# A change to a kernel

A Trainium2 kernel in Tile for eight cores. Each change is traced through the code before it is run; then its result is given, and at the end why.

## The reference

~~~python
import jax, jax.numpy as jnp
from jax import lax
import numpy as np
D_MODEL = 1024
BATCH = 1
SEQ = 1024
DEPTH = 1
D_MIX = D_MODEL
D_A = D_MIX // 2
D_B = D_MIX - D_A
HEAD_DIM = 64
N_GROUPS_A = D_A // HEAD_DIM
N_GROUPS_B = D_B // HEAD_DIM
K_SHORT = 3
K_CONFORMER = 31
K_FFN = 3
D_FF = 2816
D_IN = 3 * D_A + 2 * D_B
RMS_EPS = 1e-6
LN_EPS = 1e-5
kernel_name = "hybrid_shortconv_conformer_convffn_block"
def rmsnorm(x, g):
    xf = x.astype(jnp.float32)
    y = xf * lax.rsqrt(jnp.mean(xf * xf, axis=-1, keepdims=True) + RMS_EPS)
    return (y * g.astype(jnp.float32)).astype(x.dtype)
def layernorm(x, g, b):
    xf = x.astype(jnp.float32)
    mu = jnp.mean(xf, axis=-1, keepdims=True)
    var = jnp.mean(jnp.square(xf - mu), axis=-1, keepdims=True)
    y = (xf - mu) * lax.rsqrt(var + LN_EPS)
    return (y * g.astype(jnp.float32) + b.astype(jnp.float32)).astype(x.dtype)
def dwconv(x, w):
    k, c = w.shape
    rhs = w[:, None, :].astype(x.dtype)
    return lax.conv_general_dilated(
        x, rhs, window_strides=(1,), padding=[(k // 2, k // 2)],
        dimension_numbers=("NWC", "WIO", "NWC"), feature_group_count=c)
def setup_float32(seed: int = 0) -> dict:
    key = jax.random.key(0)
    ks = jax.random.split(key, 16)
    f32 = jnp.float32
    def nrm(k, shape, scale):
        return jax.random.normal(k, shape, f32) * scale
    return {
        "x": jax.random.normal(ks[0], (BATCH, SEQ, D_MODEL), f32),
        "norm_mix_g": 1.0 + nrm(ks[1], (DEPTH, D_MODEL), 0.05),
        "w_in": nrm(ks[2], (DEPTH, D_MODEL, D_IN), D_MODEL ** -0.5),
        "conv_a_w": nrm(ks[3], (DEPTH, K_SHORT, D_A), K_SHORT ** -0.5),
        "conv_b_w": nrm(ks[4], (DEPTH, K_CONFORMER, D_B), K_CONFORMER ** -0.5),
        "conv_b_b": nrm(ks[5], (DEPTH, D_B), 0.02),
        "ln_b_g": 1.0 + nrm(ks[6], (DEPTH, D_B), 0.05),
        "ln_b_b": nrm(ks[7], (DEPTH, D_B), 0.02),
        "w_out": nrm(ks[8], (DEPTH, D_MIX, D_MODEL), D_MIX ** -0.5),
        "norm_ffn_g": 1.0 + nrm(ks[9], (DEPTH, D_MODEL), 0.05),
        "w_gate": nrm(ks[10], (DEPTH, D_MODEL, D_FF), D_MODEL ** -0.5),
        "w_up": nrm(ks[11], (DEPTH, D_MODEL, D_FF), D_MODEL ** -0.5),
        "conv_ffn_w": nrm(ks[12], (DEPTH, K_FFN, D_FF), K_FFN ** -0.5),
        "w_down": nrm(ks[13], (DEPTH, D_FF, D_MODEL), D_FF ** -0.5),
        "norm_final_g": 1.0 + nrm(ks[14], (D_MODEL,), 0.05),
    }
def reference_float32(x, norm_mix_g, w_in, conv_a_w, conv_b_w, conv_b_b, ln_b_g, ln_b_b,
              w_out, norm_ffn_g, w_gate, w_up, conv_ffn_w, w_down, norm_final_g):
    for l in range(DEPTH):
        h = rmsnorm(x, norm_mix_g[l])
        z = jnp.einsum("bsd,de->bse", h, w_in[l])
        a_h, a_bg, a_cg, b_val, b_gate = jnp.split(
            z, [D_A, 2 * D_A, 3 * D_A, 3 * D_A + D_B], axis=-1)
        y_a = a_bg * dwconv(a_cg * a_h, conv_a_w[l])
        u = b_val * jax.nn.sigmoid(b_gate)
        u = dwconv(u, conv_b_w[l]) + conv_b_b[l].astype(u.dtype)
        y_b = jax.nn.silu(layernorm(u, ln_b_g[l], ln_b_b[l]))
        y = jnp.concatenate([y_a, y_b], axis=-1)
        x = x + jnp.einsum("bse,ed->bsd", y, w_out[l])
        h = rmsnorm(x, norm_ffn_g[l])
        g = dwconv(jnp.einsum("bsd,df->bsf", h, w_gate[l]), conv_ffn_w[l])
        v = jnp.einsum("bsd,df->bsf", h, w_up[l])
        x = x + jnp.einsum("bsf,fd->bsd", jax.nn.silu(g) * v, w_down[l])
    return rmsnorm(x, norm_final_g)
_drawn_inputs = setup_float32
def setup_float32(seed=0):
    import zlib
    import numpy as np
    out = dict(_drawn_inputs(seed))
    spreads = {}
    factors = {'conv_b_b': 4.19, 'ln_b_b': 7.642}
    for name, (base, spread) in spreads.items():
        noise = np.random.default_rng([zlib.crc32(name.encode()), seed]).standard_normal(out[name].shape)
        drawn = base * np.exp(spread * noise) if base else spread * noise
        out[name] = __import__('jax').numpy.asarray(drawn.astype(out[name].dtype))
    for name, factor in factors.items():
        out[name] = (out[name] * factor).astype(out[name].dtype)
    return out
def setup_inputs():
    return {k: jnp.asarray(v).astype(jnp.bfloat16) for k, v in setup_float32(0).items()}
def reference(**inputs):
    out = reference_float32(**{k: v.astype(jnp.float32) for k, v in inputs.items()})
    return jax.tree.map(lambda v: v.astype(jnp.bfloat16), out)
~~~

## The kernel

This version passes the check below.

~~~python
import numpy as np
import concourse.bass as bass
from concourse import mybir
from concourse.libnrt import (
    TRN2_NUM_CORES_PER_NODE as NODE,
    PhysicalAddress,
    get_dma_mask_from_physical,
    logical_to_physical_core_id,
)
from concourse.kernels.custom_comms.operand import DstId, remote_transfer
BF = mybir.dt.bfloat16
F32 = mybir.dt.float32
F32R = mybir.dt.float32r
ACT = mybir.ActivationFunctionType
ALU = mybir.AluOpType
S, D, DFF = 1024, 1024, 2816
HALO = 16
NT = 288
XP = 96
NB = 130
NF = 11
KD = D // 128
DQ = D // 4
NS = 6
NRAW = 4
def input_shard_spec():
    return {
        "conv_a_w": (None, None, "hbm"),
        "conv_b_w": (None, None, "hbm"),
        "conv_b_b": (None, "hbm"),
        "w_gate": (None, None, "hbm"),
        "w_up": (None, None, "hbm"),
        "conv_ffn_w": (None, None, "hbm"),
        "w_down": (None, "hbm", None),
    }
def _phys(arm, r):
    lg = arm.logical - arm.logical % 8 + r
    return logical_to_physical_core_id(lg, arm.node_id_4 & 1, trn_type="TRN2")
def _split_engines(src, dsts, per):
    taken, masks = 0, []
    for d in dsts:
        free = get_dma_mask_from_physical(src, d) & ~taken
        mine = [e for e in range(16) if free >> e & 1][:per]
        assert len(mine) == per
        m = sum(1 << e for e in mine)
        taken |= m
        masks.append(m)
    return masks
def kernel(tc, ins, outs):
    nc = tc.nc
    out = outs[0]
    PE, V, A, G, SP = nc.tensor, nc.vector, nc.scalar, nc.gpsimd, nc.sync
    ET = mybir.EngineType
    I = {k: v for k, v in ins.items()}
    with (
        tc.tile_pool(name="cst", bufs=1) as cst,
        tc.tile_pool(name="wts", bufs=1) as wts,
        tc.tile_pool(name="act", bufs=1) as act,
        tc.tile_pool(name="wrk", bufs=3) as wrk,
        tc.tile_pool(name="wrk2", bufs=2) as wrk2,
        tc.psum_pool(name="psb", bufs=8) as psb,
        tc.manual_schedule(engines={ET.SP, ET.PE, ET.Pool}),
    ):
        front = tc.manual_schedule(engines={ET.DVE, ET.Activation})
        front.__enter__()
        def bank(shape, dt=F32):
            return psb.tile(shape, dt, name="bank", tag="bank")
        xt = [act.tile([XP, D], BF, name=f"xt{j}", tag=f"xt{j}") for j in range(3)]
        xo = act.tile([65, 2, D], BF, name="xo")
        wi = {s: wts.tile([128, KD, 256], BF, name=f"wi{s}") for s in range(4)}
        wi[4] = act.tile([128, KD, 260], BF, name="wi4", tag="wi4")[:, :, 0:256]
        wo = wts.tile([128, 8, D], BF, name="wo")
        FC = [(0, 2), (2, 4), (4, 6), (6, 8), (8, 11)]
        wg = [wts.tile([128, KD, (b - a) * 128], BF, name=f"wg{a}") for a, b in FC]
        wu = [wts.tile([128, KD, (b - a) * 128], BF, name=f"wu{a}") for a, b in FC]
        wd = [wts.tile([128, (b - a), D], BF, name=f"wd{a}") for a, b in FC]
        NVB = 41
        vrG = cst.tile([8, 128], BF, name="vrG")
        vrA = cst.tile([8, 128], BF, name="vrA")
        vrB = cst.tile([NVB, 128], BF, name="vrB")
        cw = cst.tile([32, 256], BF, name="cw")
        gfin = cst.tile([128, DQ], BF, name="gfin")
        gf = cst.tile([128, KD], BF, name="gf")
        mask = cst.tile([128, NB], F32, name="mask")
        edge = np.zeros((128, 2), dtype="float32")
        edge[:, 1] = 1.0
        edge_d = nc.inline_tensor(edge, name="edge")
        A.preload_act_table_set("silu_and_others")
        wz = cst.tile([128, 512], BF, name="wz")
        V.memset(wz[:], 0.0)
        V.memset(xt[0][0:HALO, :], 0.0)
        idf = cst.tile([128, 128], F32, name="idf")
        G.memset(cw[:].bitcast(F32), 0.0)
        G.memset(idf[:], 1.0)
        G.affine_select(out=idf[:], in_=idf[:], pattern=[[-1, 128]], compare_op=ALU.is_equal,
                        fill=0.0, base=0, channel_multiplier=1)
        G.memset(xt[2][64:XP, :].bitcast(F32), 0.0)
        G.dma_start(out=cw[0:31, :], in_=I["conv_b_w"][0])
        G.memset(xo[0:1, 0, :].bitcast(F32), 0.0)
        G.memset(xo[64:65, 1, :].bitcast(F32), 0.0)
        G.dma_start(out=vrA[0:6, :], in_=I["conv_a_w"][0].rearrange("t (o n) -> (t o) n", n=128))
        G.dma_start(out=vrA[6:8, :], in_=I["conv_b_b"][0].rearrange("(o n) -> o n", n=128))
        G.dma_start(out=gf[:], in_=I["norm_ffn_g"][0].rearrange("(p k) -> p k", k=KD))
        idb = cst.tile([128, 128], BF, name="idb")
        V.tensor_copy(idb[:], idf[:])
        onf = cst.tile([128, 128], F32R, name="onf")
        V.memset(onf[:].bitcast(F32), 1.0)
        onb = cst.tile([128, 128], BF, name="onb")
        V.memset(onb[:], 1.0)
        onl = cst.tile([128, 128], BF, name="onl")
        V.memset(onl[:], 1.0 / 512)
        nhalf = cst.tile([128, 4], F32, name="nhalf")
        V.memset(nhalf[:], -0.5)
        V.memset(mask[:], 1.0)
        eps = cst.tile([128, 1], F32, name="eps")
        V.memset(eps[:], 1e-6)
        m32 = cst.tile([128, 32], F32, name="m32")
        V.tensor_reduce(m32[:], idf[:].rearrange("p (j c) -> p c j", c=32), mybir.AxisListType.X, ALU.add)
        w_in = I["w_in"][0].rearrange("(k p) (s h c) -> s h p k c", p=128, s=5, h=2)
        w_out = I["w_out"][0].rearrange("(b j p) d -> b p j d", b=4, p=128)
        x = I["x"][0]
        SEG_H, SEG_BG, SEG_CG, SEG_V, SEG_G = range(5)
        def rows(vec):
            return vec.rearrange("(o n) -> o n", n=128)
        def rows2(mat):
            return mat.rearrange("t (o n) -> (t o) n", n=128)
        for arm in tc.SwitchCoreId([ET.SP], n=NODE):
            r = arm.logical % 8
            q, h = r // 2, r % 2
            def load_x(j):
                lo = 256 * q - HALO + XP * j
                a, b = max(lo, 0), min(lo + XP, S)
                SP.dma_start(out=xt[j][a - lo:b - lo, :], in_=x[a:b, :])
            load_x(1)
            SP.dma_start(out=vrG[:], in_=rows(I["norm_mix_g"][0]))
            load_x(0)
            load_x(2)
            for k in range(0, KD, 4):
                SP.dma_start(out=wi[SEG_G][:, k:k + 4, :], in_=w_in[SEG_G, h][:, k:k + 4, :])
            SP.dma_start(out=wi[SEG_V][:], in_=w_in[SEG_V, h])
            for s in (SEG_H, SEG_CG, SEG_BG):
                SP.dma_start(out=wi[s][:], in_=w_in[s, h])
        LD = []
        def load_wo(b):
            LD.append(SP.dma_start(out=wo[:, 2 * b:2 * b + 2, :], in_=w_out[b]))
        load_wo(2)
        load_wo(3)
        for arm in tc.SwitchCoreId([ET.SP], n=NODE):
            r = arm.logical % 8
            b0 = 128 * r - 1
            for a in range(2):
                lo = b0 + 65 * a
                c, d = max(lo, 0), min(lo + 65, S)
                SP.dma_start(out=xo[c - lo:d - lo, a, :], in_=x[c:d, :])
            for n, t, c in ((0, 0, r > 0), (1, NB - 1, r < 7)):
                SP.dma_start(out=mask[:, t:t + 1], in_=edge_d[:, int(c):int(c) + 1])
        offB = {"lg": 0, "lb": 4, "cf0": 8, "cf1": 8 + NF, "cf2": 8 + 2 * NF}
        SP.dma_start(out=vrB[0:4, :], in_=rows(I["ln_b_g"][0]))
        SP.dma_start(out=vrB[4:8, :], in_=rows(I["ln_b_b"][0]))
        SP.dma_start(out=vrB[8:41, :], in_=rows2(I["conv_ffn_w"][0]))
        wgs = I["w_gate"][0].rearrange("(p k) c -> p k c", p=128)
        wus = I["w_up"][0].rearrange("(p k) c -> p k c", p=128)
        wds = I["w_down"][0].rearrange("(f p) d -> p f d", p=128)
        load_wo(0)
        load_wo(1)
        for c, (a, b) in enumerate(FC):
            LD.append(SP.dma_start(out=wg[c][:], in_=wgs[:, :, a * 128:b * 128]))
            LD.append(SP.dma_start(out=wu[c][:], in_=wus[:, :, a * 128:b * 128]))
        for c, (a, b) in enumerate(FC):
            LD.append(SP.dma_start(out=wd[c][:], in_=wds[:, a:b, :]))
        for s in range(4):
            SP.dma_start(out=gfin[32 * s:32 * s + 32, :],
                         in_=I["norm_final_g"][DQ * s:DQ * s + DQ].partition_broadcast(32))
        def after(later, earlier, why):
            tc.add_manual_dep(later.ins, earlier.ins.name,
                              mybir.DependencyInfo(mybir.DependencyClass.Sync, mybir.DependencyReason.DATA),
                              reason=why)
        def ordered(later, earlier, why):
            tc.add_manual_dep(later.ins, earlier.ins.name,
                              mybir.DependencyInfo(mybir.DependencyClass.NoSync, mybir.DependencyReason.DATA),
                              reason=why)
        mark = cst.tile([1, 4], F32, name="mark")
        def loads_after_send(n, i):
            after(LD[n], G.memset(mark[:, i:i + 1], 0.0), "the exchange goes first")
        CV = act.tile([128, 4, NB], BF, name="CV")
        YA = act.tile([128, 4, NB], BF, name="YA")
        HP = act.tile([128, KD, NB], BF, name="HP")
        DR = act.tile([128, 4, DQ], BF, name="DR")
        res = [act.tile([128, 8, DQ], BF, name=f"res{p}") for p in range(4)]
        own_mark = act.tile([128, 4, 16], BF, name="own_mark")
        with tc.collective(replica_groups=[list(range(8))],
                           shared_outs=[CV[:], YA[:], HP[:], DR[:], *(t[:] for t in res), own_mark[:]], sems=12) as cc:
            s_cv, s_ya, s_h = cc.sems[:3]
            s_d, s_f, s_sent = cc.sems[3:7], cc.sems[7:11], cc.sems[11]
            def warm(n, cols):
                pz = bank([128, cols])
                for _ in range(n):
                    PE.matmul(pz[:], wz[:, 0:128], wz[:, 0:cols], start=True, stop=True, skip_group_check=True)
            warm(4, 512)
            warm(1, 416)
            def columns(src, n, name, copy=V.tensor_copy):
                pv = bank([128, n], BF)
                PE.transpose(pv[:], src[:], idb[:n, :n])
                v = cst.tile([128, n], F32, name=name)
                copy(v[:], pv[:])
                return v
            xT = act.tile([128, KD, NT], BF, name="xT", tag="xT")
            ssq = act.tile([XP, 3], F32, name="ssq")
            junk = act.tile([128, D], BF, name="junk", tag="junk")
            vG = columns(vrG, 8, "vG")
            def x_tile(n, j):
                pt = bank([128, KD, XP], BF)
                for k in range(KD):
                    PE.transpose(pt[:, k, :], xt[j][:, k * 128:(k + 1) * 128], idb[:XP, :XP])
                for k in range(0, KD, 4):
                    V.tensor_tensor(xT[:, k:k + 4, XP * j:XP * (j + 1)], pt[:, k:k + 4, :],
                                    vG[:, k:k + 4].unsqueeze(2).to_broadcast([128, 4, XP]), ALU.mult)
                A.activation(junk[:XP, :], xt[j][:], ACT.Square, accum_out=ssq[:, n:n + 1])
            ms = act.tile([XP, 3], F32, name="ms")
            rs = act.tile([XP, 3], F32, name="rs")
            def x_rstd(a, b):
                G.tensor_scalar(ms[:, a:b], ssq[:, a:b], 1.0 / D, 1e-6, ALU.mult, ALU.add)
                G.tensor_tensor(rs[:, a:b], ms[:, a:b], nhalf[:XP, a:b], ALU.pow)
            def proj(seg, i, lo=0, hi=NT, mid=None, at=3, p=None, xs=None, ks=range(KD)):
                p = p or bank([128, NT])
                for k in ks:
                    PE.matmul(p[:, lo:hi], wi[seg][:, k, 128 * i:128 * (i + 1)],
                              xs[:, k, lo - 14:hi - 14] if xs else xT[:, k, lo:hi],
                              start=(k == 0), stop=(k == KD - 1), skip_group_check=True)
                    if mid and k == at:
                        mid()
                return p
            XT2 = 2 * XP
            x_tile(0, 1)
            x_tile(1, 0)
            x_rstd(0, 2)
            warm(1, 440)
            x_tile(2, 2)
            x_rstd(2, 3)
            pw = bank([128, 8, 8])
            for g in range(8):
                for s in range(4):
                    PE.matmul(pw[32 * s:32 * s + 32, g, :], cw[:, 32 * g:32 * g + 32],
                              idb[0:32, s:s + 29:4], start=True, stop=True,
                              tile_position=(0, 32 * s), skip_group_check=True)
            R = act.tile([128, NT], F32, name="R")
            dgs = {j: act.tile([XP, XP], F32R, name=f"dgx{j}") for j in range(3)}
            def x_diag(n, j):
                A.activation(dgs[j][:], idf[:XP, :XP], ACT.Copy, scale=rs[:, n:n + 1])
            x_diag(0, 1)
            x_diag(1, 0)
            wst = cst.tile([128, 64], F32, name="wst")
            A.copy(wst[:], pw[:].rearrange("p g k -> p (g k)"))
            x_diag(2, 2)
            pg0 = proj(SEG_G, 0, 0, XT2, ks=range(4))
            pg1 = proj(SEG_G, 1, 0, XT2, ks=range(4))
            proj(SEG_G, 0, 0, XT2, p=pg0, ks=range(4, KD))
            proj(SEG_G, 1, 0, XT2, p=pg1, ks=range(4, KD))
            pr = bank([128, XT2])
            for j in (1, 0):
                PE.matmul(pr[:, XP * j:XP * (j + 1)], onf[:XP, :], dgs[j][:], start=True, stop=True)
            V.tensor_copy(R[:, :XT2], pr[:])
            proj(SEG_G, 0, XT2, NT, p=pg0)
            proj(SEG_G, 1, XT2, NT, p=pg1)
            pr = bank([128, XP])
            PE.matmul(pr[:], onf[:XP, :], dgs[2][:], start=True, stop=True)
            W4 = cst.tile([128, 64, 32], BF, name="W4")
            def taps(i):
                G.tensor_tensor(W4[:, 32 * i:32 * i + 32, :],
                                wst[:, 32 * i:32 * i + 32].unsqueeze(2).to_broadcast([128, 32, 32]),
                                m32[:].unsqueeze(1).to_broadcast([128, 32, 32]), ALU.mult)
            taps(0)
            NW = 286
            u4 = act.tile([128, 8, NW], BF, name="u4", tag="u4")
            Yt = act.tile([128, 4, 258], BF, name="Yt")
            R2 = act.tile([128, NT], F32, name="R2")
            U = [act.tile([128, NT + 4], BF, name=f"u{i}") for i in range(2)]
            gts = [act.tile([128, NT], BF, name=f"gt{i}") for i in range(2)]
            def gate_in(i, pg, a, b):
                V.tensor_tensor(gts[i][:, a:b], pg[:, a:b], R[:, a:b], ALU.mult)
            def gate(i):
                th = wrk2.tile([128, NT], BF, name="th")
                A.activation(th[:], gts[i][:], ACT.Tanh, scale=0.5)
                return th
            def half_gate(th):
                w = wrk2.tile([128, NT], F32, name="w")
                V.scalar_tensor_tensor(w[:], th[:], 1.0, R[:], ALU.add, ALU.mult)
                return w
            def gated(i, w, pv_):
                V.scalar_tensor_tensor(U[i][:, :NT], pv_[:], 0.5, w[:], ALU.mult, ALU.mult)
            def replicate(i):
                for g in range(4):
                    pu = bank([128, NW])
                    for s in range(4):
                        PE.matmul(pu[32 * s:32 * s + 32, :], idb[:, 32 * g:32 * g + 32], U[i][:, s:s + NW],
                                  start=True, stop=True, tile_position=(0, 32 * s), skip_group_check=True)
                    if g % 2 == 0:
                        A.copy(u4[:, 4 * i + g, :], pu[:])
                    else:
                        V.tensor_copy(u4[:, 4 * i + g, :], pu[:])
            def conv_b(i, vA):
                pc = bank([128, 258])
                for k in range(8):
                    for g in range(4):
                        PE.matmul(pc[32 * g:32 * g + 32, :], W4[:, (4 * i + g) * 8 + k, :],
                                  u4[:, 4 * i + g, 4 * k:4 * k + 258], start=(k == 0), stop=(k == 7),
                                  tile_position=(0, 32 * g), skip_group_check=True)
                A.activation(Yt[:, 2 + i, :], pc[:], ACT.Identity, bias=vA[:, 6 + i:7 + i])
            def pair_send(idx, dst, sem):
                for arm in tc.SwitchCoreId([ET.Pool], n=NODE):
                    r = arm.logical % 8
                    h = r % 2
                    me, pa = _phys(arm, r), _phys(arm, r ^ 1)
                    masks = _split_engines(me, [me, me, pa, pa], 4)
                    tr = []
                    for t, (m, d) in enumerate(zip(masks, (me, me, pa, pa))):
                        a = PhysicalAddress.from_phys(d)
                        blk = h if t < 2 else 1 - h
                        j = t % 2
                        tr.append(remote_transfer(
                            dst_ids=[DstId(rid=a.rid, pnc=a.pnc)], dma_engine_mask=m, remote_sem=sem.sem,
                            src=Yt[:, idx + j, 128 * blk:128 * blk + NB],
                            dst=dst[:, 2 * h + j, :]))
                    cc.remote_dma_fused(tr)
                cc.wait_inc(sem, 16, acquire=[dst[:]])
            def a_h(ph):
                hh = wrk2.tile([128, 260], F32, name="hh")
                V.tensor_tensor(hh[:], ph[:, 14:274], R2[:, 14:274], ALU.mult)
                return hh
            def a_ch(pc, hh):
                ch = wrk2.tile([128, 260], BF, name="ch")
                V.tensor_tensor(ch[:], pc[:, 14:274], hh[:], ALU.mult)
                return ch
            def a_c1(i, ch):
                c1 = wrk2.tile([128, 258], F32, name="c1", tag="cx")
                A.activation(c1[:], ch[:, 0:258], ACT.Copy, scale=vA[:, 0 + i:1 + i])
                return c1
            def a_c2(i, ch, c1):
                c2 = wrk2.tile([128, 258], F32, name="c2")
                V.scalar_tensor_tensor(c2[:], ch[:, 1:259], vA[:, 2 + i:3 + i], c1[:], ALU.mult, ALU.add)
                return c2
            def a_c3(i, ch, c2):
                c3 = wrk2.tile([128, 258], F32, name="c3", tag="cx")
                V.scalar_tensor_tensor(c3[:], ch[:, 2:260], vA[:, 4 + i:5 + i], c2[:], ALU.mult, ALU.add)
                return c3
            def a_y(i, pb, c4):
                V.tensor_tensor(Yt[:, i, :], pb[:, 15:273], c4[:], ALU.mult)
            def col_sums(pc, src, ch):
                for a in range(2):
                    for j in range(ch):
                        PE.matmul(pc[:, a:a + 1], src[:, j, 2 * a:2 * a + 128], onb[:, 0:1],
                                  start=(j == 0), stop=(j == ch - 1), skip_group_check=True)
            def to_all(rc, nm):
                pb = bank([128, NB])
                dg = act.tile([128, NB], F32R, name=f"dg_{nm}")
                V.tensor_scalar_mul(dg[:, 0:128], idf[:], rc[:, 0:1])
                A.activation(dg[:, 128:NB], idf[:, 126:128], ACT.Copy, scale=rc[:, 1:2])
                def mm():
                    PE.matmul(pb[:], onf[:], dg[:], start=True, stop=True, skip_group_check=True)
                return pb, mm
            gate_in(0, pg0, 0, XT2)
            gate_in(1, pg1, 0, XT2)
            V.tensor_copy(R[:, XT2:], pr[:])
            gate_in(0, pg0, XT2, NT)
            th0 = gate(0)
            gate_in(1, pg1, XT2, NT)
            th1 = gate(1)
            for i in range(2):
                G.memset(U[i][:, NT:], 0.0)
            G.tensor_tensor(R2[:], R[:], R[:], ALU.mult)
            xp = [act.tile([65, KD, 128], BF, name=f"xp{a}", tag=f"xt{a}") for a in range(2)]
            w0, w1 = half_gate(th0), half_gate(th1)
            gated(0, w0, proj(SEG_V, 0))
            gated(1, w1, proj(SEG_V, 1))
            taps(1)
            ph0 = proj(SEG_H, 0, 14, 274, ks=range(3))
            replicate(0)
            replicate(1)
            vA = columns(vrA, 8, "vA")
            xN = act.tile([128, KD, 260], BF, name="xN", tag="wi4")
            for k in range(0, KD, 4):
                V.tensor_tensor(xN[:, k:k + 4, :], xT[:, k:k + 4, 14:274],
                                R[:, 14:274].unsqueeze(1).to_broadcast([128, 4, 260]), ALU.mult)
            conv_b(0, vA)
            conv_b(1, vA)
            pair_send(2, CV, s_cv)
            loads_after_send(2, 0)
            G.tensor_copy(xp[0][:], xo[:, 0].rearrange("p (c k) -> p k c", k=KD))
            proj(SEG_H, 0, 14, 274, p=ph0, ks=range(3, KD))
            hh0 = a_h(ph0)
            pcg0 = proj(SEG_CG, 0, 14, 274)
            pst = bank([128, NB])
            for j in range(4):
                PE.matmul(pst[:], onl[:], CV[:, j, :], start=(j == 0), stop=(j == 3), skip_group_check=True)
            cen = act.tile([128, 4, NB], BF, name="cen")
            sq = act.tile([128, 4, NB], BF, name="sq")
            for j in range(0, 4, 2):
                V.tensor_tensor(cen[:, j:j + 2, :], CV[:, j:j + 2, :],
                                pst[:].unsqueeze(1).to_broadcast([128, 2, NB]), ALU.subtract)
                A.activation(sq[:, j:j + 2, :], cen[:, j:j + 2, :], ACT.Square)
            ch0 = a_ch(pcg0, hh0)
            V.tensor_copy(xp[1][:], xo[:, 1].rearrange("p (c k) -> p k c", k=KD))
            c1_0 = a_c1(0, ch0)
            ph1 = proj(SEG_H, 1, 14, 274, xs=xN)
            hh1 = wrk2.tile([128, 260], F32, name="hh")
            A.copy(hh1[:], ph1[:, 14:274])
            pcl = bank([128, 2])
            ve = act.tile([128, 2], F32, name="ve")
            rcl = act.tile([128, 2], F32, name="rcl")
            def ln_stats():
                col_sums(pcl, sq, 4)
                V.tensor_scalar(ve[:], pcl[:], 1.0 / 512, 1e-5, ALU.mult, ALU.add)
                G.tensor_tensor(rcl[:], ve[:], nhalf[:, 0:2], ALU.pow)
            pcg1 = proj(SEG_CG, 1, 14, 274, ln_stats, 4, xs=xN)
            ct_0 = wrk2.tile([128, 258], F32, name="ct", tag="w")
            A.activation(ct_0[:], ch0[:, 2:260], ACT.Copy, scale=vA[:, 4:5])
            vB = columns(vrB, NVB, "vB", A.copy)
            c2_0 = a_c2(0, ch0, c1_0)
            ch1 = a_ch(pcg1, hh1)
            pb0 = proj(SEG_BG, 0, 15, 273, xs=xN)
            c3_0 = wrk2.tile([128, 258], F32, name="c3", tag="cx")
            G.tensor_tensor(c3_0[:], c2_0[:], ct_0[:], ALU.add)
            lr, lr_mm = to_all(rcl, "ln")
            c1_1 = a_c1(1, ch1)
            c2_1 = a_c2(1, ch1, c1_1)
            pb1 = proj(SEG_BG, 1, 15, 273, lr_mm, 1, xs=xN)
            nrm = act.tile([128, 4, NB], BF, name="nrm")
            for j in range(0, 4, 2):
                V.tensor_tensor(nrm[:, j:j + 2, :], cen[:, j:j + 2, :],
                                lr[:].unsqueeze(1).to_broadcast([128, 2, NB]), ALU.mult)
            c3_1 = a_c3(1, ch1, c2_1)
            a_y(0, pb0, c3_0)
            a_y(1, pb1, c3_1)
            pair_send(0, YA, s_ya)
            loads_after_send(6, 1)
            def colB(name, i):
                return vB[:, offB[name] + i:offB[name] + i + 1]
            DT = [(0, 3), (3, 5), (5, 7), (7, 8)]
            XM = [bank([128, b - a, NB]) for a, b in DT]
            def xm(dt):
                b = next(n for n, (a, e) in enumerate(DT) if a <= dt < e)
                return XM[b][:, dt - DT[b][0], :]
            wov = wo[:].rearrange("p b (c k) -> p b k c", k=KD)
            for dt in range(8):
                for a in range(2):
                    PE.matmul(xm(dt)[:, 65 * a:65 * a + 65], xp[a][:, dt, :], idb[:65, :65],
                              start=(a == 0 and any(dt == first for first, _ in DT)), stop=False, skip_group_check=True)
            YB = act.tile([128, 4, NB], BF, name="YB")
            for j in range(4):
                A.activation(YB[:, j, :], nrm[:, j, :], ACT.Silu, bias=colB("lb", j), scale=colB("lg", j))
                for dt in range(8):
                    PE.matmul(xm(dt), wov[:, 4 + j, dt, :], YB[:, j, :], start=False, stop=False,
                              skip_group_check=True)
            hT = act.tile([128, KD, NB], BF, name="hT")
            hs = act.tile([128, KD, NB], BF, name="hs", tag="hs")
            xr = act.tile([128, KD, 128], F32, name="xr", tag="u4")
            for b, (a, e) in enumerate(DT):
                for j in range(4):
                    for dt in range(a, e):
                        PE.matmul(xm(dt), wov[:, j, dt, :], YA[:, j, :], start=False,
                                  stop=(j == 3), skip_group_check=True)
                V.tensor_tensor(hT[:, a:e, :], XM[b][:],
                                gf[:, a:e].unsqueeze(2).to_broadcast([128, e - a, NB]), ALU.mult)
                A.activation(hs[:, a:e, :], XM[b][:], ACT.Square)
            for b, (a, e) in enumerate(DT):
                A.copy(xr[:, a:e, :], XM[b][:, :, 1:129])
            ST = [act.tile([128, NF, 128], BF, name=f"st{b}") for b in range(2)]
            RF = act.tile([128, NB], F32, name="RF")
            def chunk(f):
                c = min(f // 2, 4)
                return c, (f - FC[c][0]) * 128
            hN = act.tile([128, KD, NB], BF, name="hN")
            def unit_mm(blk, f, mid=None):
                H = HP if blk else hT if f < NRAW else hN
                c, fo = chunk(f)
                p = bank([128, NB + 128])
                if blk == f == 0:
                    for a, b in ((0, KD - 1), (KD - 1, KD)):
                        for k in range(a, b):
                            PE.matmul(p[:, :NB], wg[c][:, k, fo:fo + 128], H[:, k, :], start=(k == 0), stop=False,
                                      skip_group_check=True)
                        for k in range(a, b):
                            PE.matmul(p[:, NB:], wu[c][:, k, fo:fo + 128], H[:, k, 1:129], start=False, stop=(b == KD),
                                      skip_group_check=True)
                    return p
                for k in range(KD):
                    PE.matmul(p[:, :NB], wg[c][:, k, fo:fo + 128], H[:, k, :], start=(k == 0), stop=(k == KD - 1),
                              skip_group_check=True)
                if mid:
                    mid()
                for k in range(KD):
                    PE.matmul(p[:, NB:], wu[c][:, k, fo:fo + 128], H[:, k, 1:129], start=(k == 0),
                              stop=(k == KD - 1), skip_group_check=True)
                return p
            def unit_el(blk, f, p):
                raw = blk == 0 and f < NRAW
                if raw:
                    gs = wrk.tile([128, NB], BF, name="gs")
                    V.tensor_tensor(gs[:], p[:, :NB], RF[:], ALU.mult)
                else:
                    gs = p
                t1 = wrk.tile([128, 128], F32, name="t1")
                A.activation(t1[:], gs[:, 1:129], ACT.Copy, scale=colB("cf1", f))
                t2 = wrk.tile([128, 128], F32, name="t2")
                V.scalar_tensor_tensor(t2[:], gs[:, 0:128], colB("cf0", f), t1[:], ALU.mult, ALU.add)
                t3 = wrk.tile([128, 128], F32, name="t3")
                V.scalar_tensor_tensor(t3[:], gs[:, 2:130], colB("cf2", f), t2[:], ALU.mult, ALU.add)
                si = wrk.tile([128, 128], BF, name="si")
                last = A.activation(si[:], t3[:], ACT.Silu)
                if raw:
                    sr = wrk.tile([128, 128], BF, name="sr")
                    G.tensor_tensor(sr[:], si[:], RF[:, 1:129], ALU.mult)
                    si = sr
                return last, V.tensor_tensor(ST[blk][:, f, :], p[:, NB:], si[:], ALU.mult)
            UN = [(0, f) for f in range(NS)] + [(1, f) for f in range(NS)]
            UN += [(0, f) for f in range(NS, NF)] + [(1, f) for f in range(NS, NF)]
            pend = [unit_mm(0, 0)]
            pcf = bank([128, 2])
            col_sums(pcf, hs, KD)
            vf = act.tile([128, 2], F32, name="vf")
            V.tensor_scalar(vf[:], pcf[:], 1.0 / D, 1e-6, ALU.mult, ALU.add)
            rcf = act.tile([128, 2], F32, name="rcf")
            G.tensor_tensor(rcf[:], vf[:], nhalf[:, 0:2], ALU.pow)
            pend.append(unit_mm(0, 1))
            rf, rf_mm = to_all(rcf, "ffn")
            pend.append(unit_mm(0, 2, rf_mm))
            V.tensor_tensor(RF[:], rf[:], mask[:], ALU.mult)
            V.tensor_tensor(hN[:, 3:8, :], hT[:, 3:8, :], RF[:].unsqueeze(1).to_broadcast([128, 5, NB]), ALU.mult)
            G.tensor_tensor(hN[:, 0:3, :], hT[:, 0:3, :], RF[:].unsqueeze(1).to_broadcast([128, 3, NB]), ALU.mult)
            pend.append(unit_mm(0, 3))
            front.__exit__(None, None, None)
            XR = act.tile([128, 4, DQ], F32, name="XR", tag="xT")
            def residual(p):
                return V.transpose(XR[:, p, :].rearrange("q (c k) -> q k c", k=KD), xr[:, :, 32 * p:32 * p + 32])
            def send_to_partner(dst, src, sem):
                for arm in tc.SwitchCoreId([ET.Pool], n=NODE):
                    r = arm.logical % 8
                    me, pp = _phys(arm, r), _phys(arm, r ^ 1)
                    a = PhysicalAddress.from_phys(pp)
                    (m,) = _split_engines(me, [pp], 16)
                    cc.remote_dma(dst, src, remote_sem=sem, pid=a.pnc, routing_id=a.rid, dma_engine_mask=m)
            send_to_partner(HP[:], hN[:], s_h)
            cc.wait_inc(s_h, 16, acquire=[HP[:]])
            loads_after_send(10, 2)
            for n, (blk, f) in enumerate(UN):
                if n >= 4:
                    pend.append(unit_mm(blk, f))
                if n >= 4:
                    _, prod = unit_el(*UN[n - 4], pend[n - 4])
                if n in (12, 14, 16, 18):
                    ordered(residual((n - 12) // 2), prod, "the units go first")
            for n in range(len(UN) - 4, len(UN)):
                last, _ = unit_el(*UN[n], pend[n])
            tab = A.preload_act_table_set("sqrt_and_others")
            ordered(tab, last, "the last SiLU uses the other table")
            dp = act.tile([128, 4, DQ], BF, name="dp", tag="junk")
            def down(e, blk, p, fa, fb, end=True):
                t0 = 32 * p
                for f in range(fa, fb):
                    c, fo = chunk(f)
                    for s in range(4):
                        PE.matmul(e[32 * s:32 * s + 32, :], ST[blk][:, f, t0:t0 + 32],
                                  wd[c][:, fo // 128, DQ * s:DQ * s + DQ], start=(f == 0),
                                  stop=(end and f == NF - 1), tile_position=(0, 32 * s), skip_group_check=True)
            def partner(p, e=None):
                if e is None:
                    e = bank([128, DQ])
                    down(e, 1, p, 0, 8)
                down(e, 1, p, 8, NF)
                A.copy(dp[:, p, :], e[:])
                send_to_partner(DR[:, p, :], dp[:, p, :], s_d[p])
            BR = act.tile([128, 2, DQ], BF, name="BR", tag="hs")
            def received(p):
                cc.wait_inc(s_d[p], 16, acquire=[DR[:, p, :]])
                G.tensor_tensor(BR[:, p - 2, :] if p > 1 else XR[:, p, :], XR[:, p, :], DR[:, p, :], ALU.add)
            fs = act.tile([128, 4], F32, name="fs")
            E = [bank([128, DQ]) for _ in range(4)]
            def own(p, fa, fb):
                down(E[p], 0, p, fa, fb, p < 2)
            def add_received(p):
                for s in range(4):
                    PE.matmul(E[p][32 * s:32 * s + 32, :], idb[:, 32 * s:32 * s + 32], BR[:, p - 2, :], start=False,
                              stop=True, tile_position=(0, 32 * s), skip_group_check=True)
            def total(p):
                el = E[p]
                if p < 2:
                    el = wrk2.tile([128, DQ], F32, name="el")
                    V.tensor_tensor(el[:], E[p][:], XR[:, p, :], ALU.add)
                jk = wrk2.tile([128, DQ], BF, name="jk")
                A.activation(jk[:], el[:], ACT.Square, accum_out=fs[:, p:p + 1])
                return el
            def finish(p, el):
                pq = bank([128, 1])
                for s in range(4):
                    PE.matmul(pq[32 * s:32 * s + 32, :], m32[:], fs[:, p:p + 1], start=True, stop=True,
                              tile_position=(0, 32 * s), skip_group_check=True)
                eg = wrk2.tile([128, DQ], BF, name="eg")
                V.tensor_tensor(eg[:], el[:], gfin[:], ALU.mult)
                fe = wrk2.tile([128, 1], F32, name="fe")
                A.activation(fe[:], pq[:], ACT.Sqrt, scale=1.0 / D, bias=eps[:])
                fr = wrk2.tile([128, 1], F32, name="fr")
                V.reciprocal(fr[:], fe[:])
                V.tensor_scalar_mul(res[p][:, 0, :], eg[:], fr[:])
                for arm in tc.SwitchCoreId([ET.Pool], n=NODE):
                    r = arm.logical % 8
                    me, zz = _phys(arm, r), _phys(arm, 0)
                    a = PhysicalAddress.from_phys(zz)
                    (m,) = _split_engines(me, [zz], 8)
                    dst, src = ((own_mark[:, p, :], onb[:, 0:16]) if r == 0
                                else (res[p][:, r, :], res[p][:, 0, :]))
                    cc.remote_dma(dst, src, remote_sem=s_f[p], pid=a.pnc, routing_id=a.rid, dma_engine_mask=m,
                                  local_sem=s_sent)
                    cc.wait_inc(s_sent, 8, acquire_for_writing=[src], block_collective=p == 3)
                    if r == 0:
                        cc.wait_inc(s_f[p], 64, acquire=[res[p][:], own_mark[:, p, :]])
            e01 = [bank([128, DQ]) for _ in range(2)]
            for p in range(2):
                down(e01[p], 1, p, 0, 8)
            for p in range(2):
                partner(p, e01[p])
            partner(2)
            received(0)
            received(1)
            own(0, 0, NF)
            el0 = total(0)
            received(2)
            own(1, 0, NF)
            el1 = total(1)
            finish(0, el0)
            partner(3)
            finish(1, el1)
            received(3)
            own(2, 0, 5)
            own(2, 5, 9)
            add_received(2)
            own(2, 9, NF)
            el2 = total(2)
            own(3, 0, 5)
            finish(2, el2)
            own(3, 5, 9)
            add_received(3)
            own(3, 9, NF)
            finish(3, total(3))
            ov = out[0].rearrange("(r v t) (s c) -> v s t r c", v=4, t=32, c=DQ)
            for arm in tc.SwitchCoreId([ET.SP], n=NODE):
                if arm.logical % 8 == 0:
                    for p in range(4):
                        for s in range(4):
                            SP.dma_start(out=ov[p, s], in_=res[p][32 * s:32 * s + 32, :])
~~~

## The check

Each version is built for the chip and then run in the instruction-level simulator with its race detector on. The run must end, and the outputs must be finite and agree with the reference within bounds. A version can fail by a data race, a semaphore race, a deadlock, NaN or inf, wrong values, a read of memory that it has not written, or a refusal by the build. The simulator fills memory that was never written with NaN and refuses most reads of bytes that still belong to an earlier tile. Tile gives a tile its slot at its first write; tiles of one tag take their slots in the order in which the code first writes them, while other ready work may be reordered; a deadlock over slots is found when the kernel is built. The race detector takes semaphore waits and drains, with what follows from them, as order. Queue order serves between TensorE's matmuls and transposes, except in the row-tile case below; on another engine it does not order a compute instruction's write after an earlier compute instruction's read, whatever the distance. It also counts as data races, when nothing orders them, two engines on one PSUM bank and 32-partition quadrant, reads included; two matmuls from different row tiles of one tiling mode into one bank and quadrant; and two Pool instructions in which different Q7 cores both read or both write the same 16 partitions, the cores being counted from each operand's start partition. A wait on an engine's compute instruction covers its earlier compute instructions. Most reads of SBUF or PSUM bytes last written under another tensor's name are refused, padding included.

## Change 1, to the kernel above

~~~diff
--- before.py
+++ after.py
@@ -554,14 +554,14 @@
             tab = A.preload_act_table_set("sqrt_and_others")
             ordered(tab, last, "the last SiLU uses the other table")
             dp = act.tile([128, 4, DQ], BF, name="dp", tag="junk")
-            def down(e, blk, p, fa, fb, end=True):
+            def down(e, blk, p, fa, fb, fresh=True):
                 t0 = 32 * p
                 for f in range(fa, fb):
                     c, fo = chunk(f)
                     for s in range(4):
                         PE.matmul(e[32 * s:32 * s + 32, :], ST[blk][:, f, t0:t0 + 32],
-                                  wd[c][:, fo // 128, DQ * s:DQ * s + DQ], start=(f == 0),
-                                  stop=(end and f == NF - 1), tile_position=(0, 32 * s), skip_group_check=True)
+                                  wd[c][:, fo // 128, DQ * s:DQ * s + DQ], start=(fresh and f == 0),
+                                  stop=(f == NF - 1), tile_position=(0, 32 * s), skip_group_check=True)
             def partner(p, e=None):
                 if e is None:
                     e = bank([128, DQ])
@@ -569,23 +569,23 @@
                 down(e, 1, p, 8, NF)
                 A.copy(dp[:, p, :], e[:])
                 send_to_partner(DR[:, p, :], dp[:, p, :], s_d[p])
-            BR = act.tile([128, 2, DQ], BF, name="BR", tag="hs")
+            fs = act.tile([128, 4], F32, name="fs")
+            E = [bank([128, DQ]) for _ in range(4)]
             def received(p):
                 cc.wait_inc(s_d[p], 16, acquire=[DR[:, p, :]])
-                G.tensor_tensor(BR[:, p - 2, :] if p > 1 else XR[:, p, :], XR[:, p, :], DR[:, p, :], ALU.add)
-            fs = act.tile([128, 4], F32, name="fs")
-            E = [bank([128, DQ]) for _ in range(4)]
+            def begin(p):
+                if p == 0:
+                    return V.tensor_copy(E[0][:], XR[:, 0, :])
+                received(p)
+                V.tensor_tensor(E[p][:], XR[:, p, :], DR[:, p, :], ALU.add)
             def own(p, fa, fb):
-                down(E[p], 0, p, fa, fb, p < 2)
-            def add_received(p):
-                for s in range(4):
-                    PE.matmul(E[p][32 * s:32 * s + 32, :], idb[:, 32 * s:32 * s + 32], BR[:, p - 2, :], start=False,
-                              stop=True, tile_position=(0, 32 * s), skip_group_check=True)
+                down(E[p], 0, p, fa, fb, False)
             def total(p):
                 el = E[p]
-                if p < 2:
+                if p == 0:
+                    received(0)
                     el = wrk2.tile([128, DQ], F32, name="el")
-                    V.tensor_tensor(el[:], E[p][:], XR[:, p, :], ALU.add)
+                    V.tensor_tensor(el[:], E[p][:], DR[:, p, :], ALU.add)
                 jk = wrk2.tile([128, DQ], BF, name="jk")
                 A.activation(jk[:], el[:], ACT.Square, accum_out=fs[:, p:p + 1])
                 return el
@@ -613,34 +613,33 @@
                     cc.wait_inc(s_sent, 8, acquire_for_writing=[src], block_collective=p == 3)
                     if r == 0:
                         cc.wait_inc(s_f[p], 64, acquire=[res[p][:], own_mark[:, p, :]])
+            tail = tc.manual_schedule(engines={ET.DVE, ET.Activation})
+            tail.__enter__()
             e01 = [bank([128, DQ]) for _ in range(2)]
             for p in range(2):
                 down(e01[p], 1, p, 0, 8)
+            begin(0)
             for p in range(2):
                 partner(p, e01[p])
             partner(2)
-            received(0)
-            received(1)
+            begin(1)
             own(0, 0, NF)
             el0 = total(0)
-            received(2)
+            partner(3)
+            finish(0, el0)
+            begin(2)
             own(1, 0, NF)
+            begin(3)
             el1 = total(1)
-            finish(0, el0)
-            partner(3)
+            own(2, 0, 5)
             finish(1, el1)
-            received(3)
-            own(2, 0, 5)
-            own(2, 5, 9)
-            add_received(2)
-            own(2, 9, NF)
+            own(2, 5, NF)
             el2 = total(2)
             own(3, 0, 5)
             finish(2, el2)
-            own(3, 5, 9)
-            add_received(3)
-            own(3, 9, NF)
+            own(3, 5, NF)
             finish(3, total(3))
+            tail.__exit__(None, None, None)
             ov = out[0].rearrange("(r v t) (s c) -> v s t r c", v=4, t=32, c=DQ)
             for arm in tc.SwitchCoreId([ET.SP], n=NODE):
                 if arm.logical % 8 == 0:
~~~

### Trace

1. The diff, hunk by hunk.
 - `down`: parameter `end` becomes `fresh`; `start=(fresh and f == 0)`, `stop=(f == NF - 1)`. It touches the flags of all down matmuls.
 - `BR` (tag "hs") and `add_received` go. `received(p)` keeps only the wait on `s_d[p]`; the Pool add is gone.
 - `begin(p)` is new: VectorE writes `E[p]` in PSUM, from `XR[:, 0, :]` for p=0, or from `XR + DR` for p=1..3.
 - `own` passes `fresh=False` for every p. `total` adds `DR[:, 0, :]` for p=0 only; for p=1..3 it uses `E[p]` directly.
 - The tail is put under a manual schedule for DVE and Activation and is reordered: `begin(0)` before the partners, `begin(1)` before `own(0)`, `partner(3)` before `finish(0)`, `begin(2)` and `begin(3)` around `own(1)`.

2. Operand legality of the new instructions. `V.tensor_copy(E[0][:], XR[:, 0, :])` writes fp32 to PSUM from fp32 SBUF. `V.tensor_tensor(E[p][:], XR[:, p, :], DR[:, p, :], ALU.add)` has two SBUF inputs starting at partition 0 and an fp32 PSUM output of 256 columns, 1 KiB in one 2 KiB bank. `total(0)` has one PSUM input, `E[0]`, and one SBUF input, `DR`. VectorE may read and write PSUM this way. No Pool instruction gets a PSUM operand.

3. Who writes the bytes read? `XR[:, p, :]` comes from `residual(p)` at n=12, 14, 16, 18, so all four blocks exist before the tail. `DR[:, p, :]` comes from the partner's remote DMA and is acquired by `cc.wait_inc(s_d[p], 16, acquire=[DR[:, p, :]])`, which `begin(p)` and `total(0)` call first. `XR[:, 0, :]` and `XR[:, 1, :]` are no longer updated in place, and nothing still expects that update. Those inputs are written under their own names.

4. Does the new order wait on itself? Pool issues sends 0, 1, 2, then waits `s_d[1]`, `s_d[0]`, then send 3, the `finish(0)` send, waits `s_d[2]`, `s_d[3]`, and so on. Send 3 needs `A.copy(dp[:, 3, :])`, which on ScalarE stands behind the Square of `total(0)`; that needs `DR` block 0, sent by the partner before its first wait. The `s_d[3]` wait comes after send 3 in the same order on both cores of a pair. On r=0 the `s_f[0]` wait to 64 needs every core's `finish(0)`, which needs only blocks 0 and 1. `begin(3)` on VectorE is written before `total(1)`; it needs the partner's block 3, already sent. No cycle shows.

5. Slots of tag "bank", 8 bufs. First writes in the tail: `e01[0]`, `e01[1]`, `E[0]`, e of `partner(2)`, `E[1]`, e of `partner(3)`, pq, `E[2]`, `E[3]`, pq, pq, pq. The live count stays at most six or so: both `e01` are released after their copies, `E[0]` after `eg` or earlier through `el`. Eight slots cover it.

6. Now the accumulation itself. The first matmul of `own(0, 0, NF)` has f=0, s=0: `start=(False and True)`, so no first_mm. Its result is added where the written bit is set and overwrites where the bit is clear. The PSUM page of the Trainium skill says VectorE writes neither set nor clear those bits and that on trn2 a seed from VectorE must be 0. The seed here is the residual. The question is then what the bits of `E[0]`'s bank are when `own(0)` starts.

7. Earlier users of the banks: 22 units from `unit_mm`, more than eight slots' worth, the last of them immediately before the tail. A unit other than (0, 0) does
 `PE.matmul(p[:, :NB], ..., start=(k == 0), ...)` for k=0..7, then
 `PE.matmul(p[:, NB:], ..., start=(k == 0), ...)` for k=0..7.
 The gate group's k=0 clears the bank and sets columns 0..129. The up group's k=0 is also a first_mm on all four quadrants: it clears the bits of the whole 2 KiB bank and then sets columns 130..257. After the unit, columns 0..129 have clear bits in all quadrants and 130..257 have set bits.

8. Which slot does `E[0]` take? It is the third first write after the units; `e01[0]` and `e01[1]` are still live, because `begin(0)` is written before the first `partner`. So it cannot take a bank on which a 256-column down group has run. With slots taken in turn it lands on a bank of a late unit. The exact choice of slot is not printed; an rf bank (columns 0..129 set, the rest clear) would also leave part of 0..255 clear, as would pcf. Only a bank untouched since an XM tile of 390 columns would have them all set, and that would require four slots idle through 22 units with several units in flight.

9. Run with a unit's bank: `begin(0)` writes XR to columns 0..255. For f=0 and s=0..3, each row block of 32 partitions is its own quadrant, `N=256`. Columns 0..129 are overwritten: the residual is lost there and the bits become set. Columns 130..255 are added: seed kept. Middle trip f=5: all bits set, plain accumulation. Last trip f=10: `stop=True`, no effect. `E[0]` ends as down + XR in 126 columns and down alone in 130.

10. Then `total(0)` adds `DR` and squares: both the values and the sum of squares lack the residual in about half the columns. Everything is finite. `E[1]`, first written after `partner(0)` and `partner(1)`, might get a released `e01` bank, whose `start=(fresh and f == 0)` left columns 0..255 set; the seed would survive there. In a unit's bank it would lose residual plus the partner's half in 130 columns. pq uses of a bank set only column 0 after a clear. So the blocks may differ, but block 0 alone decides.

11. Remaining places: PSUM conflicts. VectorE's seed, the own matmuls, and ScalarE's and VectorE's reads of `E[p]` touch one tile, which Tile serializes across engines. Four column tiles at `(0, 32 * s)` write different quadrants and share one row tile. `stop` on the final f is harmless. Nothing here yields a race.

12. Weighing: order, legality, slots and sources hold. The certain weakness is a non-zero VectorE seed followed by matmuls without first_mm, on a bank whose last unit left columns 0..129 clear. The forecast is finite, wrong output with the residual missing in over half the columns of at least the first block. No error is raised before the comparison.

Verdict before the run: it gives wrong values (chance of passing: 6 in 100).

### Result

The version gave wrong values.

~~~text
AssertionError: relative error 6.206446e-01 > 2e-2
assert 0.6206446298475471 < 0.02
~~~

## Trying a fix

Steps 6, 7 and 9 found this. The relative error 0.6206 against the bound 0.02 fits seeds lost where `own` adds with no `start`. To keep the seeding, the repair must set the written bits of each `E[p]` before `begin(p)` seeds it; a zero matmul there does so.

~~~diff
--- before.py
+++ after.py
@@ -575,4 +575,5 @@
                 cc.wait_inc(s_d[p], 16, acquire=[DR[:, p, :]])
             def begin(p):
+                PE.matmul(E[p][:], wz[:, 0:128], wz[:, 0:DQ], start=True, stop=False, skip_group_check=True)
                 if p == 0:
                     return V.tensor_copy(E[0][:], XR[:, 0, :])
~~~

The zero matmul clears the bank's bits and sets them on columns 0 to 255 in all four quadrants. VectorE then writes the seed without touching the bits, so every `own` matmul adds. Tile orders the three writes across engines. The first write of each `E[p]` moves to TensorE at the same place in the code, so eight slots should still serve. The remaining risk is a race or wait that the wrong values hid, which looks small. Chance of passing: 88 in 100.

The patched version passed the check.

The run confirms the repair in the simulator; the patched version was not run on a chip. It does not show which blocks or columns lost their seed before. The patch cures the fault: the zero matmul sets the bits under each seed, and both the VectorE seeding and the new order stay. It gives up nothing of the change except four added matmuls. All four tiles are covered, and no printed line calls for another mend.

## Why change 1 failed

By the PSUM page of the Trainium skill, VectorE leaves the written bits alone, and a matmul without the start flag adds where the bit is set and overwrites where it is clear. A chip would be harmed too: the page measures this rule on trn2. Before the change each own group started at `f == 0` and was never seeded from VectorE; XR joined in `total` or through `add_received`, after that start.

The trace in hindsight. Steps 6, 7 and 9 decided it, and their counts of 130 overwritten and 126 kept columns recount correctly.

Step 4 is false: "Pool issues sends 0, 1, 2, then waits `s_d[1]`, `s_d[0]`", and so are its later Pool waits, up to `s_f[0]`. `cc.wait_inc` by default executes nothing and holds no engine; later accesses to the acquired buffers wait. Its conclusion of no cycle stands, since both the failing and the patched version ran to the comparison.

Step 8 guesses the slot, as it admits; its "four slots idle" condition rests on a slot choice that is not printed. Its claim that only a 390-column XM tile would leave columns 0..255 all set is false: the two 260-column XM tiles, whose start flag comes once each, and unit (0, 0), whose up group has `start=False`, leave them set as well.

To carry over. When a non-zero VectorE or ScalarE write to PSUM replaces the start flag of a matmul group, check that an earlier matmul on that same tile left the written bits set over all the seeded columns and quadrants; a fresh tile inherits its bank's last state. A seed of 0 is safe on trn2 whether the bits are set or clear.
